# Interleaving the first gate and up blocks of the feed-forward, with reordered input projection, normalisation steps and late operand preparation

A Trainium2 kernel in Tile, reviewed for correctness before it was run.

## The reference

~~~python
import math
import jax, jax.numpy as jnp
from jax import lax
import numpy as np
D_MODEL = 1024
BATCH = 1
SEQ = 1024
DEPTH = 1
DEC_BATCH = 1
DEC_SEQ = 64
PAST_LEN = 512
CHUNK = 64
D_MIX = D_MODEL
D_A = 3 * D_MIX // 8
D_B = D_MIX // 4
D_C = D_MIX - D_A - D_B
HGRN_HEAD = 64
HGRN_HEADS = D_A // HGRN_HEAD
HGRN_BLOCK = 16
S5_GROUP = 16
S5_GROUPS = D_B // S5_GROUP
S5_STATE = 64
LRU_BLOCK = 64
LRU_HEADS = D_C // LRU_BLOCK
CONV_W = 4
LRU_C = 8.0
D_FF = -(-8 * D_MODEL // (3 * 256)) * 256
D_IN = 4 * D_A + D_B + 2 * D_C
EPS = 1e-6
kernel_name = "hymba_hgrn2_s5_rglru_stream_step"
F32 = jnp.float32
def rmsnorm(x, w):
    x32 = x.astype(F32)
    y = x32 * lax.rsqrt(jnp.mean(x32 * x32, axis=-1, keepdims=True) + EPS)
    return (y * w.astype(F32)).astype(x.dtype)
def rms32(x, w):
    return x * lax.rsqrt(jnp.mean(x * x, axis=-1, keepdims=True) + EPS) * w.astype(F32)
def hgrn2_mixer(q, f_raw, inp, g, lb, norm_w, S0):
    Bsz, L, _ = q.shape
    q = q.astype(F32)
    f_raw = f_raw.astype(F32)
    inp = inp.astype(F32)
    f = lb + (1.0 - lb) * jax.nn.sigmoid(f_raw)
    log_f = jnp.log(f)
    k = (1.0 - lb) * jax.nn.sigmoid(-f_raw)
    nb = -(-L // HGRN_BLOCK)
    pad = nb * HGRN_BLOCK - L
    def blocks(t):
        t = jnp.pad(t, ((0, 0), (0, pad), (0, 0)))
        t = t.reshape(Bsz, nb, HGRN_BLOCK, HGRN_HEADS, HGRN_HEAD)
        return t.transpose(1, 0, 3, 2, 4)
    mask = jnp.tril(jnp.ones((HGRN_BLOCK, HGRN_BLOCK), dtype=bool))
    ref = HGRN_BLOCK // 2 - 1
    def step(S, blk):
        qb, kb, vb, gb = blk
        G = jnp.cumsum(gb, axis=2)
        Gr = G[:, :, ref:ref + 1]
        att = jnp.einsum('bhtd,bhsd->bhts', qb * jnp.exp(G - Gr), kb * jnp.exp(Gr - G))
        att = jnp.where(mask, att, 0.0)
        o = (jnp.einsum('bhts,bhsv->bhtv', att, vb)
             + jnp.einsum('bhtd,bhdv->bhtv', qb * jnp.exp(G), S))
        Gl = G[:, :, -1:]
        S = (jnp.exp(Gl)[:, :, 0, :, None] * S
             + jnp.einsum('bhsd,bhsv->bhdv', kb * jnp.exp(Gl - G), vb))
        return S, o
    S_fin, o = lax.scan(step, S0.astype(F32),
                        (blocks(q), blocks(k), blocks(inp), blocks(log_f)))
    o = o.transpose(1, 0, 3, 2, 4).reshape(Bsz, nb * HGRN_BLOCK, HGRN_HEADS, HGRN_HEAD)[:, :L]
    o = o * lax.rsqrt(jnp.mean(o * o, axis=-1, keepdims=True) + EPS)
    o = o.reshape(Bsz, L, D_A) * norm_w.astype(F32) * jax.nn.silu(g.astype(F32))
    return o, S_fin
def s5_mixer(u, lam_re, lam_im, log_dt, b_re, b_im, c_re, c_im, d, w_glu, b_glu, norm_w,
             h0_re, h0_im):
    Bsz, L, _ = u.shape
    u = u.astype(F32)
    ug = u.reshape(Bsz, L, S5_GROUPS, S5_GROUP)
    dt = jnp.exp(log_dt.astype(F32))[:, None]
    lr = jnp.minimum(lam_re.astype(F32), -1e-4)
    li = lam_im.astype(F32)
    mag = jnp.exp(lr * dt)
    a_re = mag * jnp.cos(li * dt)
    a_im = mag * jnp.sin(li * dt)
    den = lr * lr + li * li
    nr = a_re - 1.0
    gam_re = (nr * lr + a_im * li) / den
    gam_im = (a_im * lr - nr * li) / den
    b_re = b_re.astype(F32)
    b_im = b_im.astype(F32)
    bbar_re = gam_re[..., None] * b_re - gam_im[..., None] * b_im
    bbar_im = gam_re[..., None] * b_im + gam_im[..., None] * b_re
    bu_re = jnp.einsum('blgn,gpn->blgp', ug, bbar_re)
    bu_im = jnp.einsum('blgn,gpn->blgp', ug, bbar_im)
    h0_re = h0_re.astype(F32)
    h0_im = h0_im.astype(F32)
    bu_re = bu_re.at[:, 0].add(a_re * h0_re - a_im * h0_im)
    bu_im = bu_im.at[:, 0].add(a_re * h0_im + a_im * h0_re)
    ar = jnp.broadcast_to(a_re, bu_re.shape)
    ai = jnp.broadcast_to(a_im, bu_re.shape)
    def combine(e1, e2):
        a1r, a1i, b1r, b1i = e1
        a2r, a2i, b2r, b2i = e2
        return (a2r * a1r - a2i * a1i, a2r * a1i + a2i * a1r,
                a2r * b1r - a2i * b1i + b2r, a2r * b1i + a2i * b1r + b2i)
    _, _, h_re, h_im = lax.associative_scan(combine, (ar, ai, bu_re, bu_im), axis=1)
    y = (jnp.einsum('blgp,gnp->blgn', h_re, c_re.astype(F32))
         - jnp.einsum('blgp,gnp->blgn', h_im, c_im.astype(F32)))
    y = y.reshape(Bsz, L, D_B) + d.astype(F32) * u
    z = jax.nn.gelu(y)
    z = z * jax.nn.sigmoid(z @ w_glu.astype(F32) + b_glu.astype(F32))
    return rms32(z, norm_w), h_re[:, -1], h_im[:, -1]
def rglru_mixer(xb, gate, conv_w, conv_b, wa, ba, wx, bx, lam, norm_w, h0, buf):
    Bsz, L, _ = xb.shape
    xp = jnp.concatenate([buf.astype(F32), xb.astype(F32)], axis=1)
    conv_w = conv_w.astype(F32)
    xc = conv_b.astype(F32) + sum(xp[:, j:j + L] * conv_w[j] for j in range(CONV_W))
    new_buf = xp[:, L:]
    xh = xc.reshape(Bsz, L, LRU_HEADS, LRU_BLOCK)
    r = jax.nn.sigmoid(jnp.einsum('blhi,hij->blhj', xh, wa.astype(F32)).reshape(Bsz, L, D_C)
                       + ba.astype(F32))
    i = jax.nn.sigmoid(jnp.einsum('blhi,hij->blhj', xh, wx.astype(F32)).reshape(Bsz, L, D_C)
                       + bx.astype(F32))
    log_a = -LRU_C * r * jax.nn.softplus(-lam.astype(F32))
    a = jnp.exp(log_a)
    b = jnp.sqrt(-jnp.expm1(2.0 * log_a)) * (i * xc)
    b = b.at[:, 0].add(a[:, 0] * h0.astype(F32))
    def combine(e1, e2):
        return (e2[0] * e1[0], e2[0] * e1[1] + e2[1])
    _, h = lax.associative_scan(combine, (a, b), axis=1)
    y = h * jax.nn.gelu(gate.astype(F32))
    return rms32(y, norm_w), h[:, -1], new_buf
def trunk(x, s_hgrn, s_s5r, s_s5i, s_lru, s_conv, P):
    sm = jax.nn.softmax(P['hgrn_lb'].astype(F32), axis=0)
    cs = jnp.cumsum(sm, axis=0)
    lbs = cs - cs[0:1]
    splits = [D_A, 2 * D_A, 3 * D_A, 4 * D_A, 4 * D_A + D_B, 4 * D_A + D_B + D_C]
    out_h, out_sr, out_si, out_l, out_c = [], [], [], [], []
    for l in range(DEPTH):
        xn = rmsnorm(x, P['norm_mix'][l])
        proj = jnp.einsum('bld,de->ble', xn, P['w_in'][l])
        q, f_raw, inp, g, u, xr, gr = jnp.split(proj, splits, axis=-1)
        oA, hA = hgrn2_mixer(q, f_raw, inp, g, lbs[l], P['hgrn_norm'][l], s_hgrn[l])
        oB, hBr, hBi = s5_mixer(u, P['s5_lam_re'][l], P['s5_lam_im'][l], P['s5_log_dt'][l],
                                P['s5_b_re'][l], P['s5_b_im'][l], P['s5_c_re'][l],
                                P['s5_c_im'][l], P['s5_d'][l], P['s5_w_glu'][l],
                                P['s5_b_glu'][l], P['s5_norm'][l], s_s5r[l], s_s5i[l])
        oC, hC, bufC = rglru_mixer(xr, gr, P['lru_conv_w'][l], P['lru_conv_b'][l],
                                   P['lru_wa'][l], P['lru_ba'][l], P['lru_wx'][l],
                                   P['lru_bx'][l], P['lru_lam'][l], P['lru_norm'][l],
                                   s_lru[l], s_conv[l])
        mix = jnp.concatenate([oA, oB, oC], axis=-1).astype(x.dtype)
        x = x + jnp.einsum('ble,ed->bld', mix, P['w_out'][l])
        xn2 = rmsnorm(x, P['norm_ffn'][l])
        hid = (jax.nn.silu(jnp.einsum('bld,df->blf', xn2, P['w_ffn_gate'][l]))
               * jnp.einsum('bld,df->blf', xn2, P['w_ffn_up'][l]))
        x = x + jnp.einsum('blf,fd->bld', hid, P['w_ffn_down'][l])
        out_h.append(hA); out_sr.append(hBr); out_si.append(hBi)
        out_l.append(hC); out_c.append(bufC)
    y = rmsnorm(x, P['norm_final'])
    return (y, jnp.stack(out_h), jnp.stack(out_sr), jnp.stack(out_si),
            jnp.stack(out_l), jnp.stack(out_c))
def setup_inputs(seed: int = 0) -> dict:
    key = jax.random.key(seed)
    ks = iter(jax.random.split(key, 48))
    def nrm(shape, scale):
        return scale * jax.random.normal(next(ks), shape, F32)
    n = jnp.arange(S5_STATE, dtype=F32)
    u_lam = jax.random.uniform(next(ks), (DEPTH, D_C), F32, 0.9, 0.999)
    s_lam = u_lam ** (1.0 / LRU_C)
    return {
        "x_prompt": nrm((BATCH, SEQ, D_MODEL), 1.0),
        "x_sample": nrm((DEC_BATCH, DEC_SEQ, D_MODEL), 1.0),
        "state_hgrn": nrm((DEPTH, DEC_BATCH, HGRN_HEADS, HGRN_HEAD, HGRN_HEAD), 0.5),
        "state_s5_re": nrm((DEPTH, DEC_BATCH, S5_GROUPS, S5_STATE), 0.5),
        "state_s5_im": nrm((DEPTH, DEC_BATCH, S5_GROUPS, S5_STATE), 0.5),
        "state_rglru": nrm((DEPTH, DEC_BATCH, D_C), 1.0),
        "cache_conv": nrm((DEPTH, DEC_BATCH, CONV_W - 1, D_C), 1.0),
        "norm_mix": 1.0 + nrm((DEPTH, D_MODEL), 0.02),
        "w_in": nrm((DEPTH, D_MODEL, D_IN), D_MODEL ** -0.5),
        "hgrn_lb": nrm((DEPTH, D_A), 1.0),
        "hgrn_norm": 1.0 + nrm((DEPTH, D_A), 0.02),
        "s5_lam_re": -0.5 + nrm((DEPTH, S5_GROUPS, S5_STATE), 0.01),
        "s5_lam_im": jnp.pi * n + nrm((DEPTH, S5_GROUPS, S5_STATE), 0.01),
        "s5_log_dt": jax.random.uniform(next(ks), (DEPTH, S5_GROUPS), F32,
                                        math.log(1e-3), math.log(1e-1)),
        "s5_b_re": nrm((DEPTH, S5_GROUPS, S5_STATE, S5_GROUP), (2 * S5_GROUP) ** -0.5),
        "s5_b_im": nrm((DEPTH, S5_GROUPS, S5_STATE, S5_GROUP), (2 * S5_GROUP) ** -0.5),
        "s5_c_re": nrm((DEPTH, S5_GROUPS, S5_GROUP, S5_STATE), (2 * S5_STATE) ** -0.5),
        "s5_c_im": nrm((DEPTH, S5_GROUPS, S5_GROUP, S5_STATE), (2 * S5_STATE) ** -0.5),
        "s5_d": nrm((DEPTH, D_B), 1.0),
        "s5_w_glu": nrm((DEPTH, D_B, D_B), D_B ** -0.5),
        "s5_b_glu": nrm((DEPTH, D_B), 0.01),
        "s5_norm": 1.0 + nrm((DEPTH, D_B), 0.02),
        "lru_conv_w": nrm((DEPTH, CONV_W, D_C), CONV_W ** -0.5),
        "lru_conv_b": nrm((DEPTH, D_C), 0.01),
        "lru_wa": nrm((DEPTH, LRU_HEADS, LRU_BLOCK, LRU_BLOCK), LRU_BLOCK ** -0.5),
        "lru_ba": nrm((DEPTH, D_C), 0.01),
        "lru_wx": nrm((DEPTH, LRU_HEADS, LRU_BLOCK, LRU_BLOCK), LRU_BLOCK ** -0.5),
        "lru_bx": nrm((DEPTH, D_C), 0.01),
        "lru_lam": jnp.log(s_lam) - jnp.log1p(-s_lam),
        "lru_norm": 1.0 + nrm((DEPTH, D_C), 0.02),
        "w_out": nrm((DEPTH, D_MIX, D_MODEL), D_MIX ** -0.5),
        "norm_ffn": 1.0 + nrm((DEPTH, D_MODEL), 0.02),
        "w_ffn_gate": nrm((DEPTH, D_MODEL, D_FF), D_MODEL ** -0.5),
        "w_ffn_up": nrm((DEPTH, D_MODEL, D_FF), D_MODEL ** -0.5),
        "w_ffn_down": nrm((DEPTH, D_FF, D_MODEL), D_FF ** -0.5),
        "norm_final": 1.0 + nrm((D_MODEL,), 0.02),
    }
def reference(x_prompt, x_sample, state_hgrn, state_s5_re, state_s5_im, state_rglru, cache_conv,
              norm_mix, w_in, hgrn_lb, hgrn_norm, s5_lam_re, s5_lam_im, s5_log_dt, s5_b_re,
              s5_b_im, s5_c_re, s5_c_im, s5_d, s5_w_glu, s5_b_glu, s5_norm, lru_conv_w,
              lru_conv_b, lru_wa, lru_ba, lru_wx, lru_bx, lru_lam, lru_norm, w_out, norm_ffn,
              w_ffn_gate, w_ffn_up, w_ffn_down, norm_final):
    P = {
        'norm_mix': norm_mix, 'w_in': w_in, 'hgrn_lb': hgrn_lb, 'hgrn_norm': hgrn_norm,
        's5_lam_re': s5_lam_re, 's5_lam_im': s5_lam_im, 's5_log_dt': s5_log_dt,
        's5_b_re': s5_b_re, 's5_b_im': s5_b_im, 's5_c_re': s5_c_re, 's5_c_im': s5_c_im,
        's5_d': s5_d, 's5_w_glu': s5_w_glu, 's5_b_glu': s5_b_glu, 's5_norm': s5_norm,
        'lru_conv_w': lru_conv_w, 'lru_conv_b': lru_conv_b, 'lru_wa': lru_wa, 'lru_ba': lru_ba,
        'lru_wx': lru_wx, 'lru_bx': lru_bx, 'lru_lam': lru_lam, 'lru_norm': lru_norm,
        'w_out': w_out, 'norm_ffn': norm_ffn, 'w_ffn_gate': w_ffn_gate, 'w_ffn_up': w_ffn_up,
        'w_ffn_down': w_ffn_down, 'norm_final': norm_final,
    }
    bp = x_prompt.shape[0]
    z_hgrn = jnp.zeros((DEPTH, bp, HGRN_HEADS, HGRN_HEAD, HGRN_HEAD), F32)
    z_s5 = jnp.zeros((DEPTH, bp, S5_GROUPS, S5_STATE), F32)
    z_lru = jnp.zeros((DEPTH, bp, D_C), F32)
    z_conv = jnp.zeros((DEPTH, bp, CONV_W - 1, D_C), F32)
    y_prompt, hgrn_p, s5re_p, s5im_p, lru_p, conv_p = trunk(
        x_prompt, z_hgrn, z_s5, z_s5, z_lru, z_conv, P)
    y_sample, hgrn_s, s5re_s, s5im_s, lru_s, conv_s = trunk(
        x_sample, state_hgrn, state_s5_re, state_s5_im, state_rglru, cache_conv, P)
    return (y_prompt, y_sample, hgrn_p, s5re_p, s5im_p, lru_p, conv_p,
            hgrn_s, s5re_s, s5im_s, lru_s, conv_s)
_first_inputs = setup_inputs
def setup_inputs(seed=0):
    import zlib
    import numpy as np
    out = dict(_first_inputs(seed))
    spreads = {}
    factors = {'hgrn_norm': 153.855,
     's5_lam_re': 49.221,
     's5_b_glu': 8.0,
     's5_norm': 117.149,
     'lru_ba': 23.996,
     'lru_bx': 8.0,
     'lru_norm': 96.473,
     'norm_ffn': 16.683,
     'norm_final': 25.482}
    for name, (base, spread) in spreads.items():
        noise = np.random.default_rng([zlib.crc32(name.encode()), seed]).standard_normal(out[name].shape)
        drawn = base * np.exp(spread * noise) if base else spread * noise
        out[name] = __import__('jax').numpy.asarray(drawn.astype(out[name].dtype))
    for name, factor in factors.items():
        out[name] = (out[name] * factor).astype(out[name].dtype)
    return out
_narrow_inputs = setup_inputs
def setup_inputs(seed=0):
    out = dict(_narrow_inputs(seed))
    wider = {'hgrn_norm': 4.34, 's5_norm': 4.34, 'lru_norm': 4.34, 'norm_final': 3.31}
    for name, times in wider.items():
        mean = out[name].mean()
        out[name] = (mean + times * (out[name] - mean)).astype(out[name].dtype)
    return out
_drawn_inputs = setup_inputs
def setup_inputs(seed=0):
    import zlib
    import numpy as np
    out = dict(_drawn_inputs(seed))
    spreads = {}
    factors = {}
    for name, (base, spread) in spreads.items():
        noise = np.random.default_rng([zlib.crc32(name.encode()), seed]).standard_normal(out[name].shape)
        drawn = base * np.exp(spread * noise) if base else spread * noise
        out[name] = __import__('jax').numpy.asarray(drawn.astype(out[name].dtype))
    for name, factor in factors.items():
        out[name] = (out[name] * factor).astype(out[name].dtype)
    return out
~~~

## The kernel before

This version passed the check below.

Parts that the change does not touch are left out, as marked.

~~~python
import math
from contextlib import ExitStack
import concourse.bass as bass
import concourse.tile as tile
from concourse import mybir
from concourse._compat import with_exitstack
from concourse.masks import make_identity
F32 = mybir.dt.float32
F32R = mybir.dt.float32r
BF16 = mybir.dt.bfloat16
I32 = mybir.dt.int32
AF = mybir.ActivationFunctionType
OP = mybir.AluOpType
PSUM = bass.MemoryType.PSUM
D = 1024
NK = 8
SEQ = 1024
DEC = 64
DA, DB, DC = 384, 256, 384
DIN = 2560
DFF = 2816
EPS = 1e-6
TMAX = 384
NCOL = 137
NSLOT = 138
SAMP = 129
GELU_S = math.sqrt(2.0 / math.pi)
RSQRT_SEED = float(0x5F3759DF)
TINY = 1e-30
WPRIO = 400
WBUF = 5
LATER = 400
PPRIO = 330
E_MAX = 1e19
GELU_R = math.sqrt(0.044715)
GROUPS = [
# ... lines 37 to 40 left out
PARAMS = [("nm", 8), ("dt", 8), ("lb", 3), ("hn", 3), ("s5b", 2), ("s5n", 2), ("cw", 12), ("cb", 3),
          ("ba", 3), ("bx", 3), ("lam", 3), ("ln", 3), ("nf", 8), ("ny", 8), ("h0", 3), ("cc", 9),
          ("lre", 8), ("lim", 8), ("sr", 8), ("si", 8), ("d", 16)]
COL = {}
NPAR = 0
# ... lines 46 to 48 left out
NTOK = SEQ + DEC
@with_exitstack
def trunk(ctx: ExitStack, tc: tile.TileContext, I: dict, O: list):
    nc = tc.nc
    V, A, G, PE = nc.vector, nc.scalar, nc.gpsimd, nc.tensor
# ... lines 54 to 57 left out
    NOSYNC = mybir.DependencyInfo(mybir.DependencyClass.NoSync, mybir.DependencyReason.DATA)
    last_pe = [None]
    def in_order(ins):
        if last_pe[0] is not None:
            tc.add_manual_dep(ins, last_pe[0].name, NOSYNC, reason="tensor engine order")
        last_pe[0] = ins
    def mm(out, lhsT, rhs, start=True, stop=True, **kw):
        in_order(PE.matmul(out, lhsT, rhs, start=start, stop=stop, **kw).ins)
    def transpose(out, in_, idn):
        in_order(PE.transpose(out, in_, idn).ins)
    const = ctx.enter_context(tc.tile_pool(name="const", bufs=1))
    wp = ctx.enter_context(tc.tile_pool(name="wp", bufs=3))
    xin = ctx.enter_context(tc.tile_pool(name="xin", bufs=2))
    dram = ctx.enter_context(tc.tile_pool(name="dram", bufs=4, space=bass.MemoryType.DRAM))
    big = ctx.enter_context(tc.tile_pool(name="big", bufs=6))
    ident = const.tile([128, 128], F32, name="ident")
    make_identity(nc, ident)
    eps = const.tile([128, 1], F32, name="eps")
    V.memset(eps, EPS)
    ones = const.tile([128, 128], F32, name="ones")
    V.memset(ones, 1.0)
    ones_r = const.tile([128, 128], F32R, name="ones_r")
    V.tensor_copy(ones_r, ones)
    tiny = const.tile([128, 1], F32, name="tiny")
    V.memset(tiny, TINY)
    A.activation(tiny, eps, AF.Square, scale=0.0, bias=tiny)
    cols = const.tile([128, NPAR], F32, name="cols")
    small = const.tile([128, 16], F32, name="small")
# ... lines 86 to 88 left out
    def tiles_of(gi):
        T = GROUPS[gi]["T"]
        return [(o, min(128, T - o)) for o in range(0, T, 128)]
    def weights_part(src, h0, prio=WPRIO, add=True):
        n = min(4, src.shape[1] - h0)
        with tc.high_priority(offset=prio):
            raw = wp.tile([128, 4, 128], F32, tag="raw", name="raw", bufs=3)
            hi = wp.tile([128, 4, 128], F32R, tag="whi", name="whi", bufs=WBUF)
            lo = wp.tile([128, 4, 128], F32R, tag="wlo", name="wlo", bufs=WBUF)
# ... lines 98 to 102 left out
            else:
                tt(lo[:, :n, :], raw[:, :n, :], hi[:, :n, :].bitcast(F32), op=OP.subtract)
        return [(hi[:, k, :], lo[:, k, :]) for k in range(n)], ins
    def weights(src, add=True):
        return [p for h0 in range(0, src.shape[1], 4) for p in weights_part(src, h0, add=add)[0]]
    def dense(out, parts, acts, js=(0, 1, 2), key=None):
        n = len(parts)
        steps = sorted([(k, j) for k in range(n) for j in js], key=key or (lambda s: s[1] == 2))
        for i, (k, j) in enumerate(steps):
            w, a = parts[k], acts(k)
            mm(out, w[j == 2], a[j == 1], start=(i == 0 and 0 in js), stop=(i == len(steps) - 1 and 1 in js))
    tables = dict(log=False, now=[], before=[])
    def act(out, in_, func, **kw):
        ins = A.activation(out, in_, func, **kw).ins
        if (func == AF.Ln) != tables["log"]:
            tables.update(log=func == AF.Ln, before=tables["now"], now=[])
        for d in tables["before"]:
            tc.add_manual_dep(ins, d.name, NOSYNC, reason="table order")
        tables["now"].append(ins)
    def newton_rsqrt(y, x, t):
        ts(y.bitcast(I32), x.bitcast(I32), -0.5, RSQRT_SEED, op0=OP.mult, op1=OP.add)
        for _ in range(3):
            tt(t, y, y, op=OP.mult)
            stt(t, t, -0.5, x, op0=OP.mult, op1=OP.mult)
            stt(y, t, 1.5, y, op0=OP.add, op1=OP.mult)
    x1, x2, mhl, sums = {}, {}, {}, {}
    def xrow(gi, k):
        T = GROUPS[gi]["T"]
        return x1[gi][k // 4][:, k % 4, :T] if isinstance(x1[gi], list) else x1[gi][:, k, :T]
    def bigtile(name, dt=F32R):
        return big.tile([128, NK, TMAX], dt, tag="big", name=name)
    def mixhi(gi, mh):
        T = GROUPS[gi]["T"]
        for k in range(NK):
            A.copy(mh[:, k, :T], mix[gi][:, k, :T])
        mhl[gi] = [mh]
    def mixlo(gi, ml):
        T = GROUPS[gi]["T"]
        mh = mhl[gi][0]
        for k in range(NK):
            tt(ml[:, k, :T], mix[gi][:, k, :T], mh[:, k, :T].bitcast(F32), op=OP.subtract)
        mhl[gi].append(ml)
    def outproj(gi, pool, xpool, xbufs, psd):
        grp = GROUPS[gi]
        T = grp["T"]
        mh, ml = mhl[gi]
        xs = []
        for hf in range(2):
            xt = xin.tile([128, 4, TMAX], F32, tag="x", name="xt")
            nc.sync.dma_start(xt[:, :, :T], I["xT"][:, 4 * hf:4 * hf + 4, grp["tok"]:grp["tok"] + T])
            xs.append(xt)
        sacc = pool.tile([128, TMAX], F32, tag="sil" if gi == 2 else "sacc", name="sacc", bufs=2)
        sums[gi] = sacc
        acts = lambda k: (mh[:, k, :T], ml[:, k, :T])
        def finish_dm(dm, o):
            xo = xrow(gi, dm)
            tt(xo, o[:, :T], xs[dm // 4][:, dm % 4, :T], op=OP.add)
            square_sum(sacc, xo, dm, xpool, xbufs)
        first = [(weights(I["w_out"][dm], False), psd()) for dm in range(2)]
        for js in ((0, 2), (1,)):
            for parts, o in first:
                dense(o[:, :T], parts, acts, js)
        for dm in range(NK):
            if dm < 2:
                o = first[dm][1]
            else:
                parts, o = weights(I["w_out"][dm], False), psd()
                dense(o[:, :T], parts, acts)
            finish_dm(dm, o)
            yield
    def square_sum(sacc, xo, dm, pool, bufs, last=False):
        T = xo.shape[-1]
        if dm == 0:
            A.activation(sacc[:, :T], xo, AF.Square)
        else:
            t_ = pool.tile([128, TMAX], F32, tag="xT", name="sqt", bufs=bufs)
            A.activation(t_[:, :T], xo, AF.Square)
            if last:
                return t_
            tt(sacc[:, :T], sacc[:, :T], t_[:, :T], op=OP.add)
    def row_sums(gi, accs, pst):
        pn = pst()
        sc = const.tile([128, 9], F32, tag="sc", name="sc", bufs=2)
        V.memset(sc, 1.0)
        tiles = tiles_of(gi)
        for i, (off, n) in enumerate(tiles):
            for j, acc in enumerate(accs):
                mm(pn[:n, i:i + 1], acc[:, off:off + n], ones[:, 0:1], start=(j == 0),
                   stop=(j == len(accs) - 1))
        nf = sum(n == 128 for _, n in tiles)
        V.tensor_copy(sc[:, :nf], pn[:, :nf])
        if nf < len(tiles):
            n = tiles[nf][1]
            V.tensor_copy(sc[:n, nf:nf + 1], pn[:n, nf:nf + 1])
        return sc
    def inv_rms(gi, sc):
        ts(sc[:, 0:3], sc[:, 0:3], 1.0 / D, EPS, op0=OP.mult, op1=OP.add)
        newton_rsqrt(sc[:, 3:6], sc[:, 0:3], sc[:, 6:9])
        sh = const.tile([128, 3], F32R, tag="sh", name="sh", bufs=2)
        V.tensor_copy(sh, sc[:, 3:6])
        diags = []
        for i in range(2):
# ... lines 205 to 207 left out
            dg = const.tile([128, 3, 128], F32R, tag="dg", name="dg", bufs=2)
# ... lines 209 to 212 left out
    def spread(gi, diags, pst, out):
        T = GROUPS[gi]["T"]
# ... lines 215 to 221 left out
    def x2prep(gi, pool, tiles, bufs=4):
        T = GROUPS[gi]["T"]
        sacc = sums[gi]
        xh, xl = x2[gi] = tiles
        for k in range(NK):
            t_ = pool.tile([128, TMAX], F32, tag="xT", name="xT", bufs=bufs)
# ... lines 228 to 230 left out
            yield
    def weave(*gens):
        gens = list(gens)
        while gens:
# ... lines 235 to 239 left out
    with ExitStack() as ph1:
        p1 = ph1.enter_context(tc.tile_pool(name="p1", bufs=1))
        ps = ph1.enter_context(tc.tile_pool(name="ps", bufs=1, space=PSUM))
        def ps_mm():
            return ps.tile([128, 512], F32, tag="mm", name="mm", bufs=2)
        def ps_mx():
            return ps.tile([128, 512], F32, tag="mx", name="mx", bufs=6)
        def soon():
            return tc.high_priority(offset=WPRIO)
        mix = {}
        xn = {}
        rt = [p1.tile([128, TMAX], F32, tag=f"rt{gi}", name=f"rt{gi}") for gi in range(3)]
        def stats(gi, xs=None):
            T, t0 = GROUPS[gi]["T"], GROUPS[gi]["tok"]
            sc = const.tile([128, 9], F32, tag="sc", name="sc", bufs=2)
            V.memset(sc, 1.0)
            for i, (off, n) in enumerate(tiles_of(gi)):
                with tc.high_priority(offset=WPRIO):
                    xg = xin.tile([128, D], F32, tag="x", name="xg") if xs is None else xs[:, i, :]
                    nc.sync.dma_start(xg[:n], I["x"][t0 + off:t0 + off + n])
                dump = p1.tile([128, D], BF16, tag="sysb", name="dump")
                A.activation(dump[:n], xg[:n], AF.Square, accum_out=sc[:n, i:i + 1])
            with tc.high_priority(offset=WPRIO):
                return inv_rms(gi, sc)
        def xload(gi, prio=WPRIO, step=4, r=None):
            T, t0 = GROUPS[gi]["T"], GROUPS[gi]["tok"]
            raw, last = [], None
            for k in range(0, NK, step):
                with tc.high_priority(offset=prio):
                    if k % 4 == 0:
                        h = xin.tile([128, 4, TMAX], F32, tag="x", name="xraw") if r is None else r[:, k:k + 4, :]
                    h_ = h[:, k % 4:k % 4 + step, :T]
                    ins = nc.sync.dma_start(h_, I["xT"][:, k:k + step, t0:t0 + T]).ins
                    if last:
                        tc.add_manual_dep(ins, last.name, NOSYNC, reason="load order")
                    last = ins
                    raw += [h_[:, i, :] for i in range(step)]
                yield raw
        def xsplit(gi, raw, prio=0):
            T = GROUPS[gi]["T"]
            with tc.high_priority(offset=prio):
                hi, lo = xn[gi] = tuple(bigtile(f"{n}{gi}") for n in ("xh", "xl"))
            for k in range(NK):
                r, nm = raw[k], col("nm", k)
                with tc.high_priority(offset=prio):
                    ins = A.activation(hi[:, k, :T], r, AF.Copy, scale=nm).ins
                    stt(lo[:, k, :T], r, nm, hi[:, k, :T].bitcast(F32), op0=OP.mult, op1=OP.subtract)
                if k % 2 or prio:
                    yield ins
        def proj(gi, c0, pool=ps_mm):
            T = GROUPS[gi]["T"]
            hi, lo = xn[gi]
            parts = weights(I["w_in"][c0 // 128])
            o = pool()
            dense(o[:, :T], parts, lambda k: (hi[:, k, :T], lo[:, k, :T]))
            begin(clock[0])
            return o[:, :T]
        def u_cols(gi, m):
            for s0, n, kind in GROUPS[gi]["segs"]:
                c0 = GROUPS[gi]["cb"] if kind == "p" else SAMP
                yield s0, n, us[:, m, :, c0:c0 + n // 8]
        def uproj(gi, parts):
            T = GROUPS[gi]["T"]
            hi, lo = xn[gi]
            for m in range(2):
                o = ps_mm()
                dense(o[:, :T], parts[m], lambda k: (hi[:, k, :T], lo[:, k, :T]),
                      key=(lambda s: (s[1] == 2, s[0] // 4, s[1])) if gi == 2 else None)
                with tc.high_priority(offset=WPRIO):
                    for s0, n, dst in u_cols(gi, m):
                        A.copy(dst, o[:, s0:s0 + n].rearrange("p (c t) -> p t c", t=8))
        def uscale(gi):
            for m in range(2):
                for s0, n, dst in u_cols(gi, m):
                    tt(dst, dst, rt[gi][:, s0:s0 + n].rearrange("p (c t) -> p t c", t=8), op=OP.mult)
        dg = {}
        def spread_u(gi):
            spread(gi, dg[gi], ps_mx, rt[gi])
            uscale(gi)
        def begin(step):
# ... lines 320 to 329 left out
        def inproj(gi):
            grp = GROUPS[gi]
            T = grp["T"]
            R = rt[gi]
            def tile_(name, w=TMAX):
                return p1.tile([128, w], F32, tag=name, name=name)
            def work():
                return p1.tile([128, TMAX], F32, tag="xT", name="work", bufs=2)
            for p in range(3):
                o = proj(gi, 1792 + 128 * p)
                with tc.high_priority(offset=WPRIO):
                    xr = tile_("xr", TMAX + 6)
                    off = 0
                    for s0, n, kind in grp["segs"]:
# ... lines 344 to 407 left out
        def unit(gi, p, u):
            grp = GROUPS[gi]
            T = grp["T"]
            nch = T // 64
            xr = u["xr"]
            def tmp(name, w=TMAX, bufs=1):
                return p1.tile([128, w], F32, tag=name, name=name, bufs=bufs)
# ... lines 415 to 487 left out
            D = eb[:, :T].rearrange("p (c b i) -> p c b i", b=4, i=16)[:, :, :, 15]
# ... lines 489 to 514 left out
            def turned(src, name, cp):
                dst = p1.tile([128, 3, 128], F32, tag=name, name="turned")
# ... lines 517 to 586 left out
            S = St[p]
# ... lines 588 to 622 left out
        ck = p1.tile([128, 30, 8], F32, tag="ck", name="ck")
        PW = p1.tile([128, 2, 9, 8], F32, tag="PW", name="PW")
        WB = p1.tile([128, 2, 17, 8], F32, tag="WB", name="WB")
        WA = p1.tile([128, 2, 9, 8], F32, tag="WA", name="WA")
        tw = p1.tile([128, 2, 8, 8], F32, tag="tw", name="tw")
        PR = p1.tile([128, 2, 8, 8], F32, tag="PR", name="PR")
# ... lines 629 to 637 left out
        def s5_params():
# ... lines 639 to 658 left out
            t3 = p1.tile([128, 3, 8], F32, tag="ct3", name="ct3")
            ti = p1.tile([128, 8], I32, tag="cti", name="cti")
# ... lines 661 to 718 left out
            ta, tb = ck[:, 26:30, :], p1.tile([128, 4, 8], F32, tag="ctb", name="ctb")
# ... lines 720 to 747 left out
        def t2k(name, shape, **kw):
            return p1.tile(shape, F32, tag=name, name=name, **kw)
        def s5_quarter(qd):
# ... lines 751 to 786 left out
            MV = t2k("sMV", [128, 2, 2, 128])
# ... lines 788 to 808 left out
            MT = t2k("sMT", [128, 4, 128])
# ... lines 810 to 831 left out
            X = [t2k(f"sX{i}", [128, 2, NSLOT]) for i in range(2)]
# ... lines 833 to 849 left out
            H = []
# ... lines 851 to 858 left out
            tt(t2, Wi, H[1], op=OP.mult)
            tt(X[0], t1, t2, op=OP.subtract)
            G.tensor_tensor(t1, Wr, H[1], op=OP.mult)
            tt(t2, Wi, H[0], op=OP.mult)
# ... lines 863 to 870 left out
            for q in range(2):
                hs = slice(64 * q, 64 * q + 64)
                py = ps_mx()
                for j in range(2):
                    o = py[:, NCOL * j:NCOL * j + NCOL]
                    mm(o, MT[:, 2 * j + q, :], U2[:, 2 * j + q, :], start=True, stop=False)
                    mm(o, car[hs, j, 1:9, :].rearrange("p t n -> p (t n)"), X[0][hs, j, 0:NCOL],
                       start=False, stop=False)
                    mm(o, cai[hs, j, 1:9, :].rearrange("p t n -> p (t n)"), X[1][hs, j, 0:NCOL],
                       start=False, stop=True)
                with soon():
                    A.copy(ysv[:, :, q, :], py[:, :2 * NCOL].rearrange("p (j c) -> p j c", j=2))
            with soon():
                nc.sync.dma_start(yd[qd].rearrange("g t n c -> (t n) g c"), ysb)
            if qd == 3:
                yield 1
# ... lines 887 to 890 left out
        def finish():
            mixlo(0, bigtile("ml0"))
            mixhi(1, bigtile("mh1"))
            x1[0] = bigtile("x1_0", F32)
            yield 2
            nc.gpsimd.dma_start(fin_out, fin)
            yield 5
            flush_exp(flush_ln())
            yield 2
            mixhi(2, bigtile("mh2"))
            sc = row_sums(0, [sums[0]], ps_mx)
            diags = inv_rms(0, sc)
            yield 2
            spread(0, diags, ps_mx, sums[0])
            yield 2
        def s5_post():
            ys = [xin.tile([128, 8, NCOL], F32, tag="x", name="ys") for _ in range(2)]
            for qd in range(4):
                for g in range(4):
                    r0 = 64 * (qd % 2) + 16 * g
                    with soon():
                        nc.sync.dma_start(ys[qd // 2][r0:r0 + 16], yd[qd][g].rearrange("t n c -> n t c"))
            for ci, (a, b) in enumerate(((0, 3), (3, 6), (6, 8))):
                spawn(s5_gate(ys, ci, a, b), 3 * ci)
        def mixhi0():
            mixhi(0, bigtile("mh0"))
            yield 1
        def s5_gate(ys, ci, a, b):
# ... lines 919 to 930 left out
            for m in range(2):
                pg = ps_mx()
                for k in range(2):
                    mm(pg[:, :w], wglu[:, k, 128 * m:128 * m + 128], zf[k],
                       start=(k == 0), stop=(k == 1))
                pgs.append(pg)
            gts = [t2k(nm, [128, 3 * NCOL]) for nm in ("sMT", "sMV")]
            with soon():
                for m in range(2):
                    gt = gts[m]
# ... lines 941 to 943 left out
            sq = p1.tile([128, w], F32, tag=("sU2", "sysb", "st1")[ci], name="sq")
# ... lines 945 to 991 left out
        cidx = p1.tile([128, 128], I32, tag="qm", name="cidx")
        ridx = p1.tile([128, 128], I32, tag="km", name="ridx")
        m16 = p1.tile([128, 128], I32, tag="m16", name="m16")
        m32 = p1.tile([128, 64], I32, tag="m32", name="m32")
        mt = p1.tile([128, 128], I32, tag="Q2", name="mt")
        mf = p1.tile([128, 128], F32, tag="kh", name="mf")
        mg = p1.tile([128, 128], F32, tag="vt", name="mg")
        G.iota(cidx, pattern=[[1, 128]], base=0, channel_multiplier=0)
        G.iota(ridx, pattern=[[0, 128]], base=0, channel_multiplier=1)
        ones_h = p1.tile([128, 128], F32, tag="ones_h", name="ones_h")
# ... lines 1002 to 1004 left out
        smask = p1.tile([128, TMAX], BF16, tag="sm", name="sm")
        G.memset(smask, 1.0)
        G.memset(smask.rearrange("p (b i) -> p b i", i=16)[:, :, 0:1], 0.0)
        am = p1.tile([128, 2, 3, 128], F32, tag="am", name="am")
        G.memset(am, 0.0)
        k32 = p1.tile([128, TMAX], F32, tag="k32", name="k32")
        G.memset(k32, 0.0)
        St = []
        for p in range(3):
            l = []
            for i in range(2):
                t_ = p1.tile([128, 128], F32, tag=f"S{p}{i}", name=f"S{p}{i}")
# ... lines 1017 to 1019 left out
        hist = p1.tile([128, 5, 128], F32, tag="hist", name="hist")
        G.memset(hist, 0.0)
        tail = p1.tile([128, 3, 3], F32, tag="tail", name="tail")
        G.memset(tail, 0.0)
        hlast = p1.tile([128, 3], F32, tag="hlast", name="hlast")
        G.memset(hlast, 0.0)
        with tc.high_priority(offset=3000):
            nc.sync.dma_start(cols, I["cols"])
        warmup = ps_mm()
        for _ in range(12):
            mm(warmup[:, :128], ones, ones)
        ld = xload(2, 2000, 2)
        raw = next(ld)
        split = xsplit(2, raw, 2000)
        wu = [[], []]
        order = []
        def part(m, h0):
            p, ins = weights_part(I["w_in"][12 + m], h0, 2000)
            wu[m] += p
            order.append(ins)
        for k in range(NK):
            order.append(next(split))
            if k % 2 and k < NK - 1:
                next(ld)
            if k in (1, 5):
                part(0, k - k % 4)
        part(1, 0)
        part(1, 4)
        run(split)
        for i in range(1, len(order)):
            tc.add_manual_dep(order[i], order[i - 1].name, NOSYNC, reason="load order")
        with tc.high_priority(offset=1500):
            xraw1 = bigtile("xraw1", F32)
        raw1 = list(xload(1, 1500, 4, xraw1))[-1]
        us = big.tile([128, 2, 8, NCOL], F32, tag="big", name="us")
        G.memset(us[:, :, :, 128:129], 0.0)
        wab = p1.tile([128, 3, 128], F32, tag="wab", name="wab")
        wxb = p1.tile([128, 3, 128], F32, tag="wxb", name="wxb")
        wglu = p1.tile([128, 2, 256], F32, tag="wglu", name="wglu")
        bc4 = p1.tile([128, 4, 8, 16], F32, tag="bc4", name="bc4")
        uproj(2, wu)
        with tc.high_priority(offset=900):
            xg0 = big.tile([128, 3, D], F32, tag="big", name="xg0")
        run(xsplit(1, raw1, 600))
        raw = list(xload(0, 1000))[-1]
        uproj(1, wu)
        run(xsplit(0, raw))
        dg[0] = stats(0, xg0)
        uproj(0, wu)
        for t_, n in ((bc4, "s5bc"), (wab, "wa"), (wxb, "wx"), (wglu, "wglu")):
            nc.sync.dma_start(t_, I[n])
        tt(mf, cidx, ridx, op=OP.is_ge)
        ts(cidx, cidx, 4, None, op0=OP.arith_shift_right)
# ... lines 1073 to 1082 left out
        def u_out():
            for qd in range(4):
                m, r0 = qd // 2, 64 * (qd % 2)
                ud.append(dram.tile([4, 8, 16, NCOL], F32, tag="ud", name="ud"))
                yd.append(dram.tile([4, 8, 16, NCOL], F32, tag="yd", name="yd"))
                with soon():
                    for g in range(4):
                        nc.sync.dma_start(ud[qd][g].rearrange("t n c -> n t c"),
                                          us[r0 + 16 * g:r0 + 16 * g + 16, m])
        lbv, oml, spn = small[:, 0:3], small[:, 3:6], small[:, 6:9]
        e0, e1, e2 = small[:, 9:12], small[:, 12:15], p1.tile([128, 3], F32, tag="e2b", name="e2")
        tt(e0, col("lb", 0, 3), col("lb", 0, 3), op=OP.subtract)
        act(e0, e0, AF.Exp)
        V.reciprocal(e1, e0)
# ... lines 1097 to 1106 left out
        acc = p1.tile([128, 3], F32, tag="e3", name="e3")
# ... lines 1108 to 1114 left out
        sp4 = p1.tile([128, 6], F32, tag="sp8", name="sp4")
        ts(sp4[:, 0:3], spn, 4.0, None, op0=OP.mult)
        ts(sp4[:, 3:6], spn, -4.0, None, op0=OP.mult)
        hc = p1.tile([128, 16], F32, tag="hc", name="hc")
# ... lines 1119 to 1124 left out
        fin = p1.tile([128, 56], F32, tag="fin", name="fin")
        lsq = p1.tile([128, TMAX], F32, tag="lsq", name="lsq")
        s5_params()
        for gi in range(3):
            mix[gi] = bigtile(f"mix{gi}", F32)
            if gi == 1:
                samp = p1.tile([128, 3, 128], F32, tag="rt0", name="samp")
# ... lines 1132 to 1145 left out
    p2 = ctx.enter_context(tc.tile_pool(name="p2", bufs=1))
    ps2 = ctx.enter_context(tc.tile_pool(name="ps2", bufs=1, space=PSUM))
    def ps_q():
        return ps2.tile([128, 512], F32, tag="q", name="q", bufs=8)
    ps_t = ps_d = ps_q
    def extile(name, dt=F32R):
        return p2.tile([128, NK, TMAX], dt, tag="ex", name=name, bufs=2)
    def temp(name):
        return p2.tile([128, TMAX], F32, tag="xT", name=name, bufs=4)
    def first():
        return tc.high_priority(offset=WPRIO)
    warm = p2.tile([128, 1], F32, name="warm")
    A.activation(warm, eps, AF.Silu)
    res = dram.tile([128, NK, NTOK], F32, tag="res", name="res", bufs=1)
    def keep(gi):
        T, t0 = GROUPS[gi]["T"], GROUPS[gi]["tok"]
        parts = x1[gi] if isinstance(x1[gi], list) else [x1[gi]]
        n = NK // len(parts)
        for i, p in enumerate(parts):
            nc.gpsimd.dma_start(res[:, n * i:n * i + n, t0:t0 + T], p[:, :, :T])
    keep(0)
    keep(1)
    x1[2] = [p2.tile([128, 4, GROUPS[2]["T"]], F32, tag="st", name="x1_2", bufs=2) for _ in range(2)]
    ops = {}
    def scaled(gi):
        for k in range(NK):
            xo = xrow(gi, k)
            stt(xo, xo, col("nf", k), sums[gi][:, :TMAX], op0=OP.mult, op1=OP.mult)
            if k % 2:
                yield
    def operand(name, halves, a, b=None, op=None, eng=None):
        hi, lo = ops[name] = halves
        for k in range(4):
            src = xrow(a[0], a[1] + k)
            if b is not None:
                t_ = temp("xs")
                (eng or V).tensor_tensor(t_, src, xrow(b[0], b[1] + k), op=op)
                src = t_
            A.copy(hi[:, k, :], src)
            tt(lo[:, k, :], src, hi[:, k, :].bitcast(F32), op=OP.subtract)
            if k % 2:
                yield
    def halves(t_):
        return t_[:, 0:4, :], t_[:, 4:8, :]
    b11, b21, b12, b22 = (0, 0), (0, 4), (1, 0), (1, 4)
    def preps():
        yield from scaled(0)
        yield from operand("b11", halves(bigtile("o_b11")), b11)
        yield from operand("d1", halves(extile("o_d1")), b21, b11, OP.subtract)
        yield from scaled(1)
        yield from operand("b22", halves(extile("o_b22")), b22)
        yield from operand("s", halves(bigtile("o_s")), b11, b22, OP.add)
    def preps_late():
        yield from operand("d2", halves(bigtile("o_d2")), b12, b22, OP.subtract)
        yield from operand("r2", halves(bigtile("o_r2")), b21, b22, OP.add, G)
        yield from operand("r1", [xin.tile([128, 4, TMAX], F32R, tag="x", name="o_r1") for _ in range(2)],
                           b11, b12, OP.add, G)
    mixlo(2, bigtile("ml2"))
    x2preps = preps()
    for i, _ in enumerate(outproj(2, p2, p2, 4, ps_d)):
        if i == 1:
            with first():
                diags = inv_rms(1, row_sums(1, [sums[1]], ps_t))
        if i == 3:
            spread(1, diags, ps_t, sums[1])
        for _ in range(2 if i else 0):
            next(x2preps, None)
    weave(x2preps)
    keep(2)
    for _ in preps_late():
        pass
    def write_y(gi, diags, out):
        T, t0 = GROUPS[gi]["T"], GROUPS[gi]["tok"]
        out = spread(gi, diags, ps_t, None if gi == 2 else out)
        pieces = (0, 1, 2, 4, 6, 8) if gi == 2 else (0, 2, 4, 6, 8)
        for k0, k1 in zip(pieces, pieces[1:]):
            for k in range(k0, k1):
                xo = x1[gi][:, k, :T]
                tt(xo, xo, out[:, :T], op=OP.mult)
            nc.sync.dma_start(y_out[:, k0:k1, t0:t0 + T], x1[gi][:, k0:k1, :T])
    def wsplit(src):
        hi = wp.tile([128, 4, 128], F32R, tag="whi", name="whi", bufs=WBUF)
        lo = wp.tile([128, 4, 128], F32R, tag="wlo", name="wlo", bufs=WBUF)
        A.copy(hi, src)
        tt(lo, src, hi.bitcast(F32), op=OP.subtract)
        return [(hi[:, k, :], lo[:, k, :]) for k in range(4)]
    def product(out, parts, name, start=True):
        hi, lo = ops[name]
        for j in range(3):
            for k in range(4):
                mm(out[:, :TMAX], parts[k][j == 2], (lo if j == 1 else hi)[:, k, :],
                   start=start and j == 0 and k == 0, stop=j == 2 and k == 3, skip_group_check=True)
    def raws(src0, src1):
        def load(pool, tag, n, src):
            t_ = pool.tile([128, 4, 128], F32, tag=tag, name="raw", bufs=n)
            nc.sync.dma_start(t_, src)
            return t_
        with first():
            a22 = load(wp, "raw", 3, src1[:, 4:8, :])
            a21 = load(p2, "rw", 2, src1[:, 0:4, :])
            a11 = load(wp, "raw", 3, src0[:, 0:4, :])
            a12 = load(p2, "rw", 2, src0[:, 4:8, :])
        return a11, a12, a21, a22
    def plain(parts, post, m):
        T = GROUPS[2]["T"]
        xh, xl = x2[2]
        o = ps_q()
        dense(o[:, :T], parts, lambda k: (xh[:, k, :T], xl[:, k, :T]))
        with first():
            post(m, 2, o[:, :T])
    def quad(src, m, post, with_g2):
        a11, a12, a21, a22 = raws(src[m], src[m + 1])
        def summed(a, b, op):
            with first():
                t_ = p2.tile([128, 4, 128], F32, tag="sm", name="sm", bufs=1) if op == OP.add else a
                tt(t_, a, b, op=op)
                return wsplit(t_)
        def single(a):
            with first():
                return wsplit(a)
        oa, ob, oc = ps_q(), ps_q(), ps_q()
        product(oa, summed(a21, a22, OP.add), "b11")
        t_ = temp("t")
        with first():
            A.copy(t_, oa[:, :TMAX])
        product(ob, summed(a11, a12, OP.add), "b22")
        with first():
            tt(t_, ob[:, :TMAX], t_, op=OP.add)
        product(oc, summed(a11, a22, OP.add), "s")
        with first():
            tt(t_, oc[:, :TMAX], t_, op=OP.subtract)
        w22 = single(a22)
        product(oa, w22, "d1", False)
        w11 = single(a11)
        product(ob, w11, "d2", False)
        with first():
            post(m + 1, 0, oa[:, :TMAX])
            post(m, 1, ob[:, :TMAX])
        if with_g2:
            plain(w11 + single(a12), post, m)
            plain(single(a21) + w22, post, m + 1)
        for x_, y_, name, acc, mm_, g in ((a12, a22, "r2", oa, m, 0), (a21, a11, "r1", ob, m + 1, 1)):
            o = ps_q()
            product(o, summed(x_, y_, OP.subtract), name)
            u = temp("u")
            with first():
                tt(u, o[:, :TMAX], t_, op=OP.add)
                tt(u, acc[:, :TMAX], u, op=OP.add)
                post(mm_, g, u)
    ffg = [2, 4, 4, 4, 4, 4]
    f0 = 0
    for fi, nf in enumerate(ffg):
        hid = {}
        for m in range(f0, f0 + nf):
            hid[m] = [p2.tile([128, NTOK], F32R, tag=tag, name=tag, bufs=4) for tag in ("hh", "hl")]
        def span(t_, gi):
            return t_[:, GROUPS[gi]["tok"]:GROUPS[gi]["tok"] + GROUPS[gi]["T"]]
        def gated(m, gi, src):
            A.activation(span(sil[m % 2], gi), src, AF.Silu)
        def upped(m, gi, src):
            T = GROUPS[gi]["T"]
            hh, hl = (span(t_, gi) for t_ in hid[m])
            h = span(sil[m % 2], gi)
            tt(h, src, h, op=OP.mult)
            A.copy(hh, h)
            tt(hl, h, hh.bitcast(F32), op=OP.subtract)
        for m in range(f0, f0 + nf, 2):
            sil = [p2.tile([128, NTOK], F32, tag="sil", name="sil", bufs=2) for _ in range(2)]
            quad(I["w_gate"], m, gated, m > 0)
            if m == 0:
                with first():
                    diags = inv_rms(2, row_sums(2, [sums[2]], ps_t))
                spread(2, diags, ps_t, sums[2])
                weave(x2prep(2, p2, (bigtile("x2h2"), bigtile("x2l2"))))
            quad(I["w_up"], m, upped, m > 0)
            if m == 0:
                for src, post in ((I["w_gate"], gated), (I["w_up"], upped)):
                    for i in range(2):
                        plain(weights(src[i], False), post, i)
        last = fi == len(ffg) - 1
        if last:
            for gi in range(3):
                T, t0 = GROUPS[gi]["T"], GROUPS[gi]["tok"]
                x1[gi] = bigtile("x1r", F32)
                nc.gpsimd.dma_start(x1[gi][:, :, :T], res[:, :, t0:t0 + T])
        def down(parts, gi, dm, st):
            T, t0 = GROUPS[gi]["T"], GROUPS[gi]["tok"]
            o = ps_d()
            dense(o[:, :T], parts, lambda k: (hid[f0 + k][0][:, t0:t0 + T], hid[f0 + k][1][:, t0:t0 + T]))
            with first():
                if st is None:
                    tt(x1[gi][:, dm, :T], o[:, :T], x1[gi][:, dm, :T], op=OP.add)
                else:
                    (A.copy if gi == 1 else V.tensor_copy)(st[:, t0:t0 + T], o[:, :T])
        for gi in range(3) if last else (None,):
            if last:
                sacc = p2.tile([128, TMAX], F32, tag="sil", name="sacc", bufs=2)
            for dm in range(NK):
                parts = weights(I["w_down"][dm][:, f0:f0 + nf, :], False)
                st = None if last else p2.tile([128, NTOK], F32, tag="st", name="st", bufs=2)
                for g in (gi,) if last else range(3):
                    down(parts, g, dm, st)
                if not last:
                    nc.gpsimd.dma_start(res[:, dm, :], st, accum_op=OP.add)
                if last:
                    xo = x1[gi][:, dm, :GROUPS[gi]["T"]]
                    part = square_sum(sacc, xo, dm, p2, 4, gi == 2 and dm == NK - 1)
                    A.activation(xo, xo, AF.Copy, scale=col("ny", dm))
                if dm == 2 and gi:
                    with tc.high_priority(offset=WPRIO):
                        pend = inv_rms(gi - 1, row_sums(gi - 1, [prev], ps_t))
                if dm == 4 and gi:
                    write_y(gi - 1, pend, prev)
            prev = sacc if last else None
        if last:
            write_y(2, inv_rms(2, row_sums(2, [prev, part], ps_t)), prev)
        f0 += nf
_OUTS = [(128, NK, NTOK), (128, 56), (2, 3, 128, 128)]
def lay_out(inputs):
    import numpy as np
    a = {k: np.asarray(v) for k, v in inputs.items()}
    r128 = lambda name: a[name].reshape(-1, 128)
    rows = {
        "nm": r128("norm_mix"), "dt": np.repeat(a["s5_log_dt"].reshape(8, 2), 64, axis=1),
# ... lines 1370 to 1374 left out
        "d": np.tile(a["s5_d"].reshape(16, 16), (1, 8)),
# ... lines 1376 to 1410 left out
def kernel(**inputs):
# ... lines 1412 to 1416 left out
    for name, a in lay_out(inputs).items():
        arrays[f"in_{name}_dram"] = a
        args[name] = nc.dram_tensor(f"in_{name}_dram", a.shape, mybir.dt.from_np(a.dtype),
                                    kind="ExternalInput").ap()
    outs = [nc.dram_tensor(f"out_{i}_dram", s, F32, kind="ExternalOutput").ap()
# ... lines 1422 to 1427 left out
~~~

## The change

The change aims to keep the tensor engine fed at two places where it waits. At the start, the two column blocks of the group-2 `u` projection advance together, in the order in which their weights and activations arrive. At the start of the feed-forward, the gate and up Strassen products for rows 0 and 1 run as two generators in lockstep. The late operands, the group-2 row sums and the spread are slotted between their steps. The group-2 sum of squares moves to an `hh` slot so that both `sil` slots are free from the beginning, and several normalisation steps get an earlier place or a higher priority.

~~~diff
--- before.py
+++ after.py
@@ -150,9 +150,9 @@
         for hf in range(2):
             xt = xin.tile([128, 4, TMAX], F32, tag="x", name="xt")
             nc.sync.dma_start(xt[:, :, :T], I["xT"][:, 4 * hf:4 * hf + 4, grp["tok"]:grp["tok"] + T])
             xs.append(xt)
-        sacc = pool.tile([128, TMAX], F32, tag="sil" if gi == 2 else "sacc", name="sacc", bufs=2)
+        sacc = pool.tile([128, TMAX], F32, tag="hh" if gi == 2 else "sacc", name="sacc", bufs=4 if gi == 2 else 2)
         sums[gi] = sacc
         acts = lambda k: (mh[:, k, :T], ml[:, k, :T])
         def finish_dm(dm, o):
             xo = xrow(gi, dm)
@@ -300,12 +300,21 @@
                 yield s0, n, us[:, m, :, c0:c0 + n // 8]
         def uproj(gi, parts):
             T = GROUPS[gi]["T"]
             hi, lo = xn[gi]
+            acts = lambda k: (hi[:, k, :T], lo[:, k, :T])
+            os = [ps_mm() for _ in range(2)]
+            if gi == 2:
+                for ks, js in ((range(4), (0,)), (range(4, 8), (0,)), (range(8), (1,)), (range(8), (2,))):
+                    for m in range(2):
+                        for j in js:
+                            for k in ks:
+                                mm(os[m][:, :T], parts[m][k][j == 2], acts(k)[j == 1],
+                                   start=(j == 0 and k == 0), stop=(j == 2 and k == 7))
             for m in range(2):
-                o = ps_mm()
-                dense(o[:, :T], parts[m], lambda k: (hi[:, k, :T], lo[:, k, :T]),
-                      key=(lambda s: (s[1] == 2, s[0] // 4, s[1])) if gi == 2 else None)
+                o = os[m]
+                if gi != 2:
+                    dense(o[:, :T], parts[m], acts)
                 with tc.high_priority(offset=WPRIO):
                     for s0, n, dst in u_cols(gi, m):
                         A.copy(dst, o[:, s0:s0 + n].rearrange("p (c t) -> p t c", t=8))
         def uscale(gi):
@@ -898,9 +907,10 @@
             flush_exp(flush_ln())
             yield 2
             mixhi(2, bigtile("mh2"))
             sc = row_sums(0, [sums[0]], ps_mx)
-            diags = inv_rms(0, sc)
+            with soon():
+                diags = inv_rms(0, sc)
             yield 2
             spread(0, diags, ps_mx, sums[0])
             yield 2
         def s5_post():
@@ -1040,12 +1050,12 @@
         for k in range(NK):
             order.append(next(split))
             if k % 2 and k < NK - 1:
                 next(ld)
-            if k in (1, 5):
-                part(0, k - k % 4)
-        part(1, 0)
-        part(1, 4)
+            if k in (1, 3):
+                part(k // 2, 0)
+            if k in (5, 7):
+                part(k // 2 - 2, 4)
         run(split)
         for i in range(1, len(order)):
             tc.add_manual_dep(order[i], order[i - 1].name, NOSYNC, reason="load order")
         with tc.high_priority(offset=1500):
@@ -1202,19 +1212,19 @@
                            b11, b12, OP.add, G)
     mixlo(2, bigtile("ml2"))
     x2preps = preps()
     for i, _ in enumerate(outproj(2, p2, p2, 4, ps_d)):
-        if i == 1:
+        if i == 0:
             with first():
                 diags = inv_rms(1, row_sums(1, [sums[1]], ps_t))
-        if i == 3:
-            spread(1, diags, ps_t, sums[1])
+        if i == 2:
+            with first():
+                spread(1, diags, ps_t, sums[1])
         for _ in range(2 if i else 0):
             next(x2preps, None)
     weave(x2preps)
     keep(2)
-    for _ in preps_late():
-        pass
+    late = preps_late()
     def write_y(gi, diags, out):
         T, t0 = GROUPS[gi]["T"], GROUPS[gi]["tok"]
         out = spread(gi, diags, ps_t, None if gi == 2 else out)
         pieces = (0, 1, 2, 4, 6, 8) if gi == 2 else (0, 2, 4, 6, 8)
@@ -1252,9 +1262,54 @@
         o = ps_q()
         dense(o[:, :T], parts, lambda k: (xh[:, k, :T], xl[:, k, :T]))
         with first():
             post(m, 2, o[:, :T])
-    def quad(src, m, post, with_g2):
+    def opening(src, post):
+        bufs = [0]
+        def fresh(dm, k):
+            bufs[0] += 1
+            pool, tag, n = ((wp, "raw", 3), (p2, "rw", 2))[bufs[0] % 2]
+            t_ = pool.tile([128, 4, 128], F32, tag=tag, name="raw", bufs=n)
+            nc.sync.dma_start(t_, src[dm][:, k:k + 4, :])
+            return t_
+        def summed(a, b, op):
+            with first():
+                x_, y_ = fresh(*a), fresh(*b)
+                tt(x_, x_, y_, op=op)
+                return wsplit(x_)
+        a11, a12, a21, a22 = (0, 0), (0, 4), (1, 0), (1, 4)
+        oa, ob, oc = ps_q(), ps_q(), ps_q()
+        t_ = temp("t")
+        product(oa, summed(a21, a22, OP.add), "b11")
+        with first():
+            A.copy(t_, oa[:, :TMAX])
+        yield
+        product(oa, weights_part(src[1], 4, add=False)[0], "d1", False)
+        with first():
+            post(1, 0, oa[:, :TMAX])
+        yield
+        product(ob, summed(a11, a12, OP.add), "b22")
+        with first():
+            tt(t_, ob[:, :TMAX], t_, op=OP.add)
+        yield
+        product(oc, summed(a11, a22, OP.add), "s")
+        with first():
+            tt(t_, oc[:, :TMAX], t_, op=OP.subtract)
+        yield
+        product(ob, weights_part(src[0], 0, add=False)[0], "d2", False)
+        with first():
+            post(0, 1, ob[:, :TMAX])
+        yield
+        for x_, y_, name, acc, m, g in ((a12, a22, "r2", oa, 0, 0), (a21, a11, "r1", ob, 1, 1)):
+            o = ps_q()
+            product(o, summed(x_, y_, OP.subtract), name)
+            u = temp("u")
+            with first():
+                tt(u, o[:, :TMAX], t_, op=OP.add)
+                tt(u, acc[:, :TMAX], u, op=OP.add)
+                post(m, g, u)
+            yield
+    def quad(src, m, post):
         a11, a12, a21, a22 = raws(src[m], src[m + 1])
         def summed(a, b, op):
             with first():
                 t_ = p2.tile([128, 4, 128], F32, tag="sm", name="sm", bufs=1) if op == OP.add else a
@@ -1280,11 +1335,10 @@
         product(ob, w11, "d2", False)
         with first():
             post(m + 1, 0, oa[:, :TMAX])
             post(m, 1, ob[:, :TMAX])
-        if with_g2:
-            plain(w11 + single(a12), post, m)
-            plain(single(a21) + w22, post, m + 1)
+        plain(w11 + single(a12), post, m)
+        plain(single(a21) + w22, post, m + 1)
         for x_, y_, name, acc, mm_, g in ((a12, a22, "r2", oa, m, 0), (a21, a11, "r1", ob, m + 1, 1)):
             o = ps_q()
             product(o, summed(x_, y_, OP.subtract), name)
             u = temp("u")
@@ -1310,19 +1364,31 @@
             A.copy(hh, h)
             tt(hl, h, hh.bitcast(F32), op=OP.subtract)
         for m in range(f0, f0 + nf, 2):
             sil = [p2.tile([128, NTOK], F32, tag="sil", name="sil", bufs=2) for _ in range(2)]
-            quad(I["w_gate"], m, gated, m > 0)
-            if m == 0:
-                with first():
-                    diags = inv_rms(2, row_sums(2, [sums[2]], ps_t))
-                spread(2, diags, ps_t, sums[2])
-                weave(x2prep(2, p2, (bigtile("x2h2"), bigtile("x2l2"))))
-            quad(I["w_up"], m, upped, m > 0)
-            if m == 0:
-                for src, post in ((I["w_gate"], gated), (I["w_up"], upped)):
-                    for i in range(2):
-                        plain(weights(src[i], False), post, i)
+            if m:
+                quad(I["w_gate"], m, gated)
+                quad(I["w_up"], m, upped)
+                continue
+            both = [opening(I["w_gate"], gated), opening(I["w_up"], upped)]
+            for i in range(7):
+                if i == 2:
+                    with first():
+                        diags = inv_rms(2, row_sums(2, [sums[2]], ps_t))
+                if i == 3:
+                    with first():
+                        spread(2, diags, ps_t, sums[2])
+                    run2 = x2prep(2, p2, (bigtile("x2h2"), bigtile("x2l2")))
+                if i in (0, 2, 4):
+                    for _ in range(2):
+                        next(late)
+                for g in both:
+                    next(g)
+            for _ in run2:
+                pass
+            for src, post in ((I["w_gate"], gated), (I["w_up"], upped)):
+                for i in range(2):
+                    plain(weights(src[i], False), post, i)
         last = fi == len(ffg) - 1
         if last:
             for gi in range(3):
                 T, t0 = GROUPS[gi]["T"], GROUPS[gi]["tok"]
~~~

## The check

The check is the build for the chip, then a run in the instruction-level simulator with its race detector on. The run must end, and the outputs must be finite and agree with the reference within bounds. The ways it can end:

A. it passes
B. a data race: two accesses to the same memory (SBUF, PSUM or DRAM) that nothing orders, a PSUM bank conflict among them
C. a semaphore race: a wait that different increments can meet, or an increment or clear that is not ordered with a wait and can change what the wait sees
D. deadlock or hang: instructions wait on each other for ever, whether the build finds the cycle, the simulator stops, or the run times out
E. NaN or inf turns up in an output or on the way
F. wrong values: finite, but they differ from the reference by more than the check allows
G. a read of memory that was never written or still holds another tile's data, or an access out of bounds
H. the build refuses the kernel: no space, an operand or instruction that the hardware rules do not allow, or a check of the builder such as low-precision accumulation
I. the chip stops the program with an error

## The review, before the run

**Input projection.** The new schedule calls `part(0,0)`, `part(1,0)`, `part(0,4)`, `part(1,4)` at k = 1, 3, 5, 7. Each `wu[m]` therefore still holds its eight pairs in order. Four of the five `whi`/`wlo` slots are held, as before. The `order` chain stays monotone and nothing in it waits on a later entry.

`uproj(2)` keeps two accumulations open, `os[0]` and `os[1]`, in tag `mm` with two banks. The warm-up tile has no reader, so its bank frees after its last matmul. Each group starts once (`j == 0 and k == 0`), stops once (`j == 2 and k == 7`) and covers 24 products. The Trainium skill's page "PSUM — Partial Sum Buffer" says a starting matmul clears written bits only in its own bank. The tiles are 512 fp32 wide, a full bank each, so interleaving does not disturb either sum. For the other groups the second tile is first written only when its `dense` begins.

**`sacc` in `hh`.** The size is the tag's maximum and `bufs=4` agrees with `hid`. `sums[2]` lives until `x2prep`. With `hid[0]` and `hid[1]` that makes three of four slots. `hid[3]` takes the `sacc` slot and `hid[4]` waits for group 0's `down`, both earlier in tensor-engine order.

**Generators.** `opening` has seven yields (five plus two in the loop) and is advanced seven times, so every product and `post` is issued. `preps_late` yields six times and is advanced six times. `d2` is complete at i=0, `r2` at i=2 and `r1` at i=4. They are consumed at steps 4, 5 and 6, so no `ops[...]` lookup comes early. `x2[2]` is set when `run2` runs, before `plain`.

**Algebra.** `t_` copies `oa` before `d1` accumulates into it, and program order gives the write-after-read wait. `weights_part(src[1], 4)` is a22 and `weights_part(src[0], 0)` is a11. Posts go to (1,0), (0,1), (0,0), (1,1), then (0,2), (1,2), so all of `hid` is written. Gate precedes up in each step, so `sil` is written before `upped` reads it.

**PSUM `q`, 8 banks.** Two `oa` are live from step 0, two `ob` from step 2 and two `oc` at step 3: six. The row-sum tile, the spread tile and the later `o` tiles are transient. The peak fits.

**Tag `xT`, 4 slots: the place deserving least trust.** The two `t_` tiles are held from step 0 to step 6, so two slots serve everything else. First writes run: four `xs` of d2, both `t_`, four `xs` of r2, four of r1, the `u` tiles, then eight from `x2prep`.
- The `xs` of d2 and r2 need big slots, freed when `outproj(2)` has consumed `mh2` and `ml2`.
- Those of r1 need the `x` slots, freed by the residual add in the same `outproj`.
- Each `u` needs only its product and `t_`.

No entry depends on a later one, so there is no cycle.

**Big pool, 6 slots.** The holders are `x1_0`, `x1_1`, `o_b11`, `o_s`, `o_d2` and `o_r2`. `x2h2` and `x2l2` need the two `x1` slots, which free after r1 at i=4. `x2prep` writes after the loop, so its position is right.

**Weights.** `fresh` alternates `rw` (2) and `raw` (3). Each sum uses one of each, in tensor-engine order; the add or subtract releases the `raw` tile and `wsplit` the `rw` tile.

**Normalisation order.** `row_sums(1)` at i=0 uses sums finished in phase 1. `spread(1)` at i=2 precedes `scaled(1)`, which begins at i=5. The two `dg` slots are freed by each spread before the next `inv_rms`. The `soon()` in `finish` changes priority only.

**Other.** No new tags, so space is unchanged. `quad` lost `with_g2` at both definition and calls. Numerics differ only in summation order inside fp32 accumulation. What remains is risk in omitted lines, mainly the bodies of `spread`, `inv_rms` and `weights_part`.

A 88%, B 2%, C 1%, D 4%, E 1%, F 2%, G 1%, H 1%, I 0%

Forecast: A

## The result

The version passed the check. It also gave the right result on a Trainium2 chip.

## Which parts matter

Each of these was run through the same check:

- the change without its part at lines 154 to 154 (from `sacc = pool.tile([128, TMAX], F32, tag="sil" if gi == 2 else "sacc", n`) of the kernel before: deadlocked ("DeadlockException: Deadlock detected! / Tile sc_13913 (needed by I-13914, InstMemset from kernel.py::186) is waiting for a slot of tag 'sc' (without tag= or offset=, a tile's tag is its name) of pool 'const' (bufs=2); all of that tag's slots are held by sc_13521, sc_13753. / Tile sil_6474 (needed by I-6758, InstActivation from kernel.py::1358) is waiting for a slot of tag 'sil' (without tag= or offset=, a tile's tag is its name) of pool 'p2' (bufs=2); all of that tag's slots are held by sacc_6044, sil_6475.")
- the change without its part at lines 304 to 902 (from `for m in range(2):`) of the kernel before: passed the check

## Why

The run with one part left out marks the most important place: where the group-2 sum of squares lives. The passing version puts it in a four-slot tag, with `tag="hh" if gi == 2 else "sacc"`. With `sil` kept for it, the build deadlocked.

**What the deadlock shows.** `sacc` is first written in `outproj(2)`. The `sil` pair is created later as a list, so `sil_6474` is `sil[0]` and `sil_6475` is `sil[1]`.
- `sil[1]` is first written at i=1, by `post(1, 0, oa[:, :TMAX])`, and takes the second slot.
- `sil[0]` is first written at i=4, by `post(0, 1, ob[:, :TMAX])`, an `InstActivation` in `gated`. It waits for `sacc_6044`.
- `x2prep` takes `sacc = sums[gi]` and is drained only after the loop, by `for _ in run2:`. The holder was created before the waiter, but it is released after it in code order.

**What closes the ring.** The message does not print this link. It comes from counting the `xT` tag, which has four slots.
- Both `t_` tiles are held to i=6.
- At i=5 the gate `u` goes to `gated(0, 0, u)`, which needs `sil[0]`. The up `u` goes to `upped`, which reads the same tile.
- Two `t_` and two `u` fill the four slots. The next first writes in that tag are the `u` tiles of i=6, which must read the `t_` tiles before those are released, so neither they nor the tiles of `x2prep` get a slot.

In the kernel before, the gate block ran alone. One `t_` and two `u` left a slot, so `x2prep` could finish and release `sacc`.

The `sc` line is most likely downstream. `V.memset(sc, 1.0)` has no input and can run ahead, and the last block calls `row_sums` three times on a two-slot tag. Which calls own the three printed tiles is not shown.

**Why `hh` works.** With `sacc`, `hid[0]` and `hid[1]`, three of four slots are taken during the opening block, so nothing there waits for `sacc` to be released.

**Generator counts.** `opening` yields seven times and is advanced seven times. `preps_late` yields six times and is advanced six. The operands `d2`, `r2` and `r1` are complete at i = 0, 2 and 4 and used at i = 4, 5 and 6. Moving both `late` steps of an operand past its use would raise a missing-key error in `ops[name]`. Moving its second step alone would leave the key present and half of the operand not yet written where the product is traced (neither was run).

**Place of `x2prep`.** `run2` is made at i=3 but drained after the loop. By then `r1` has read `x1_0` and `x1_1`, whose big slots `x2h2` and `x2l2` need. Draining it at i=3 would put its `xT` tiles ahead of the `xs` tiles of `r1`, which must run before those big slots are released. That would probably make another ring (not run).

**Numbers.** `A.copy(t_, oa[:, :TMAX])` stands before `d1` accumulates into `oa`, and the add of `ob` into `t_` stands before `d2`. After step 3, `t_` is the `s` product minus the `b11` and `b22` products. Adding `oa` and `ob` restores the Strassen sums for (0,0) and (1,1). Swapping a copy with the accumulation after it would give finite wrong values (not run).

**Input projection.** For group 2 the new `uproj` keeps two sums open in two full-bank tiles, with one start and one stop each. The run without the part at lines 304 to 902, which also holds the `soon()` around `inv_rms(0, sc)`, passed. Neither edit is needed for correctness.

**Not settled.** The remaining hunks were not reverted one by one. The bodies of `x2prep`, `spread` and `inv_rms` are partly left out. No run shown says whether the new order is faster.

## On a chip

For this version there is evidence from a chip, since it gave the right result on a Trainium2 chip. A simulator pass alone, even with the race detector on, would leave open what the chip does. Nothing shown gives timings.

## The review in hindsight

The forecast was right. The counts of yields against `next` calls and the slot count for `sacc` in `hh` carried it, and `xT` was fairly named as the place of least trust.

There is one real gap in the `xT` argument. "Each `u` needs only its product and `t_`" covers how a `u` starts, not how it is released. A `u` leaves its slot only after `gated` or `upped`, and at i=5 both need `sil[0]`. The `sil` tag was never counted, and that is the tag in which the reverted version stops. The kernel before has the same order of first writes in `sil` and passed, so that list alone does not decide it. Listing `sacc`, `sil[1]` and `sil[0]` by first write, with what releases `sacc` and the `xT` slots held at i=5, would have shown that `sacc` could not stay in `sil`.

One detail is also off. In the second block `quad` posts `m + 1` first, so `hid[3]` is first written before `hid[2]`, and it is `hid[2]` that can need the slot `sacc` leaves. The conclusion is unaffected.

## What to carry to other kernels

When two blocks that ran one after the other are interleaved, recount every shared tag with both sets of temporaries alive: here `xT` went from one held `t_` to two, and with `sacc` left in `sil` the spare slot that let `x2prep` run was gone. For each tile, count what its release needs as well as what its first write needs. A long-lived tile in a small tag is dangerous if its last reader comes later in the code than another tile's first write in that tag; moving it to a tag with room removed the deadlock here.
